# A change to a kernel

A Trainium2 kernel in raw Bass. Each change is traced through the code before it is run; then its result is given, and at the end why.

## The inputs

From the reference program:

~~~python
D_MODEL = 1024
BATCH = 1
SEQ = 512
DEPTH = 2
DEC_BATCH = 8
DEC_SEQ = 4
PAST_LEN = 512
PAGE_SIZE = 128
N_MIXERS = 2
N_ATTN_LAYERS = (DEPTH + 1) // 2
N_REC_LAYERS = DEPTH // 2
N_HEADS = 16
HEAD_DIM = D_MODEL // N_HEADS
KV_GROUPS = 2
HEADS_PER_GROUP = N_HEADS // KV_GROUPS
CMP_BLOCK = 32
CMP_STRIDE = 16
CMP_HIDDEN = 256
SEL_BLOCK = 64
SEL_TOPK = 16
WINDOW = 512
Q_BLOCK = 64
NSA_Q_COLS = N_HEADS * HEAD_DIM
NSA_KV_COLS = 6 * KV_GROUPS * HEAD_DIM
NSA_IN_COLS = NSA_Q_COLS + NSA_KV_COLS + 3 * N_HEADS
ATTN_SCALE = HEAD_DIM ** -0.5
FORCE_SCORE = 1e6
NEG_INF = -1e30
D_RNN = D_MODEL
RG_BLOCKS = 4
RG_BLOCK_DIM = D_RNN // RG_BLOCKS
RG_CONV = 4
RG_C = 8.0
D_FF = 3 * D_MODEL
FFN_CONV = 3
D_PLE = 256
ALPHA = (2 * DEPTH) ** 0.25
BETA = (8 * DEPTH) ** -0.25
LN_EPS = 1e-5
kernel_name = 'nsa_rglru_convffn_hybrid_step'
~~~

The reference program's inputs, by name, type and shape:

~~~text
x_prompt: float32 [1, 512, 1024]
x_sample: float32 [8, 4, 1024]
cache_nsa_kv: float32 [1, 40, 128, 4, 2, 64]
cache_nsa_win: float32 [1, 8, 512, 2, 2, 64]
state_rglru_h: float32 [1, 8, 1024]
state_rglru_conv: float32 [1, 8, 3, 1024]
state_ffn_conv: float32 [2, 8, 2, 6144]
page_table: int32 [8, 4]
p_prompt: float32 [2, 1, 512, 256]
p_sample: float32 [2, 8, 4, 256]
nsa_w_in: float32 [1, 1024, 1840]
nsa_w_out: float32 [1, 1024, 1024]
nsa_cmp_pe: float32 [1, 2, 32, 64]
nsa_cmp_w1: float32 [1, 2, 32, 64, 256]
nsa_cmp_b1: float32 [1, 2, 256]
nsa_cmp_w2: float32 [1, 2, 256, 64]
rg_w_in: float32 [1, 1024, 2048]
rg_conv_w: float32 [1, 4, 1024]
rg_conv_b: float32 [1, 1024]
rg_gate_a_w: float32 [1, 4, 256, 256]
rg_gate_a_b: float32 [1, 1024]
rg_gate_x_w: float32 [1, 4, 256, 256]
rg_gate_x_b: float32 [1, 1024]
rg_lambda: float32 [1, 1024]
rg_w_out: float32 [1, 1024, 1024]
ffn_w_up: float32 [2, 1024, 6144]
ffn_conv_w: float32 [2, 3, 6144]
ffn_conv_b: float32 [2, 6144]
ffn_w_down: float32 [2, 3072, 1024]
ln_mix_g: float32 [2, 1024]
ln_mix_b: float32 [2, 1024]
ln_ffn_g: float32 [2, 1024]
ln_ffn_b: float32 [2, 1024]
ple_w_proj: float32 [2, 256, 1024]
ple_w_gate: float32 [2, 1024, 1024]
~~~

## The kernel

This version passes the check below. Parts that the changes do not touch are left out, as marked.

~~~python
from contextlib import ExitStack
import numpy as np
import concourse.bass as bass
from concourse import mybir
F32 = mybir.dt.float32
F32R = mybir.dt.float32r
BF16 = mybir.dt.bfloat16
I32 = mybir.dt.int32
ALU = mybir.AluOpType
ACT = mybir.ActivationFunctionType
AX_X = mybir.AxisListType.X
P = 128
D = 1024
KT = D // P
SEQ = 512
NB, NS = 8, 4
HALF = 272
HP = 256
TOK = 2 * HALF
# ... lines 20 to 22 left out
NJ = 8
PAGES = 4
NC = 31
SCALE = HD ** -0.5
NEG = -1e30
ALPHA = 4 ** 0.25
EPS = 1e-5
FT = 24
THIRD = 8
CH = KT * P
OPW = 4624
OPR = OPW // 8
# ... lines 35 to 42 stand in the diff
    taker, pair, bank, last_user = [], [], [], []
    piece, load_after, slot_of, turn_of, load_order = [], [], [], [], []
    turns, slot_freed = [0] * 4, [None] * 4
    where, piece_at = {}, {}
# ... lines 47 to 53 left out
    def new_piece(kind, at):
        piece.append((kind, at))
# ... lines 56 to 60 left out
    def item(who, p, its_banks, pieces):
        o = len(taker)
        taker.append(who)
        pair.append(p)
        bank.append(its_banks)
        for c in pieces:
            last_user[c] = o
        return o
    def plain(name, tiles, takers, chunks_of, pair_of=None):
# ... lines 70 to 72 left out
        for _ in range(n_chunks):
# ... lines 74 to 78 left out
        for n in range(tiles):
            p = pair_of(n) if pair_of else len(taker) % 2
            item(takers(n), p, (2 * p, 2 * p + 1), [base + c for c in chunks_of(n)])
    def crossed(name):
        first_piece[name], first_item[name] = len(piece), len(taker)
        for d in range(2):
            slots = (2, 3, next_slot(), next_slot())
            c = [chunk(slot) for slot in slots]
            if d == 0:
                load_order[-2:-2] = c[0:2]
                load_order.extend(c[2:4])
# ... lines 90 to 108 stand in the diff
    plain("w_out", 8, lambda n: "dve", one)
    for layer in (0, 1):
        if layer == 1:
# ... lines 112 to 117 left out
        for t in range(3):
            plain(f"up{layer}{t}", 16, lambda n: "act", one, lambda n: (1, 0, 2, 3)[n % 4])
            if t in CROSSED:
# ... lines 121 to 127 left out
    before = [sorted({x for b in bank[o] for x in [max((x for x in range(o) if b in bank[x]), default=None)] if x is not None})
              for o in range(len(bank))]
# ... lines 130 to 132 left out
 SLOT_OF, TURN_OF, WHERE, PIECE_AT) = plan()
N_CHUNKS, N_PIECES = len(SLOT_OF), len(PIECE)
RAWS, SLOTS, AHEAD = 2, 4, 3
def taken(o):
    return TAKER[o], sum(1 for t in TAKER[:o + 1] if t == TAKER[o])
# ... lines 138 to 150 left out
def build(nc, a, outs):
    ctx = ExitStack()
    with ctx:
        def sb(name, cols, dt=F32, parts=P):
            return ctx.enter_context(nc.sbuf_tensor(name, [parts, cols], dt))
        def sem(name):
            return ctx.enter_context(nc.semaphore(name))
# ... lines 158 to 160 left out
        HI, LO = sb("HI", SLOTS * CH, F32R), sb("LO", SLOTS * CH, F32R)
# ... lines 162 to 164 left out
        GL_AT = X_AT - 4 * OPW
        GH_AT = GL_AT - 4 * OPW
# ... lines 167 to 188 left out
        (CACHE, VM, KS, QS, KC, GT, GS, _, KT4, KR, XPR, VH_), at = carve(0, sizes)
        (_, W2, HPR, AT, _, GTC, _, HS), _ = carve(at, [128, 256, 128, 578, 30, TOK, 0, 1024])
# ... lines 191 to 199 left out
        (PB,), _ = carve(at, [2048])
# ... lines 201 to 213 left out
        LATER = [nc.alloc_sbuf_tensor_at(f"LATER{e}", [P, 96], F32, offset=GH_AT - 4 * 256 + 384 * e)[:, :] for e in range(2)]
# ... lines 215 to 219 left out
        (PP, SQ, RS, LT), at_ln = carve(0, [KT * TOK, 2 * TOK, TOK, 2 * TOK])
        at_taps = NA - (9 * U + 3 * HALF + 48 * 34)
        (EXT, CV, G1, PR_EVEN, ST, CS), _ = carve(at_taps, [4 * U, 4 * U, U, 3 * HALF, 48 * 16, 48 * 18])
        (MP, _, DELTA, PRAW), _ = carve(at_ln, [TOK, TOK, TOK, 2 * TOK])
        XS2 = over("XS2", ARENA_AT, at_ln + TOK, TOK)
        BLOCK, TRIO = 4 * P, 3 * HALF
        (TF, PR_ODD, SUMS, MORE), at_end = carve(4 * TRIO, [4 * TRIO, TOK, 2 * BLOCK, 2 * CH])
# ... lines 227 to 235 stand in the diff
        (REC, RR, VV, REXT, RCV, RTM, LAST), _ = carve(0, [KT * TOK, KT * TOK, KT * TOK, 2 * UR, UR, 2 * TOK, 8 * 36])
        GB = nc.alloc_sbuf_tensor_at("GB", [P, KT * TOK], F32, offset=GL_AT)[:, :]
        def t3(ap, n=KT):
            return ap.rearrange("p (k t) -> p k t", k=n)
        X3, PP3, REC3, RR3, VV3, GB3 = t3(X[:, :]), t3(PP), t3(REC), t3(RR), t3(VV), t3(GB)
        XH3, XL3 = t3(XH[:, 0:KT * TOK]), t3(XL[:, 0:KT * TOK])
        GH3, GL3 = t3(GH[:, 0:KT * TOK]), t3(GL[:, 0:KT * TOK])
        OPERANDS = ((XH, XL, XH3, XL3), (GH, GL, GH3, GL3))
# ... lines 244 to 254 left out
        def product_halves(p):
            if p % 2:
                return halves(PR_ODD)
            return PR_EVEN.rearrange("p (s t) -> p s t", s=3)[:, 0:3:2, :]
        def banks(o):
            b = 2 * PAIR[o]
            return PS[:, b:b + 2, 0:HALF]
# ... lines 262 to 268 stand in the diff
        act_chain, dve_chain, pool_chain = sem("act_chain"), sem("dve_chain"), sem("pool_chain")
        phase_end = sem("phase_end")
        x_back = sem("x_back")
# ... lines 272 to 296 left out
        delta_ready, x_biased = sem("delta_ready"), sem("x_biased")
# ... lines 298 to 302 left out
        prod_done = sem("prod_done")
# ... lines 304 to 313 left out
        PROD0 = (2, 2 + 24 + 8 + 2)
# ... lines 315 to 396 left out
            def did(self, ins):
                self.n += 1
                ins.then_inc(self.s, 1)
            def sync(self):
                self.eng.wait_ge(self.s, self.n)
        def wait_taken(eng, o):
            who, n = taken(o)
            eng.wait_ge(act_took if who == "act" else dve_took, n)
        def up_item(layer, m):
            return O0[f"up{layer}{m // 16}"] + m % 16
        def down_item(layer, t, n):
            return O0[f"down{layer}{t}"] + n
        def product_item(layer, t, d, step, q):
            return WHERE[f"down{layer}{t}", d, step, q]
        def product_piece(layer, t, d, step, q):
            return PIECE_AT[f"down{layer}{t}", d, step, q]
        def product_bank(o):
# ... lines 414 to 423 stand in the diff
            return FIRST_BLOCK[n]
        def at_phase(eng, n):
            eng.wait_ge(phase_end, 3 * n)
            if n == 1:
                eng.wait_ge(tr_done, 2)
            elif n == 2:
                eng.wait_ge(ot_done, 2)
            elif n == 3:
                eng.wait_ge(tile_done, O0["rec"])
        def landed(eng, c):
            eng.wait_ge(raw_landed[SLOT_OF[c]], 16 * TURN_OF[c])
        def nth(c):
            return sum(1 for kind, _ in PIECE[:c + 1] if kind == PIECE[c][0])
        def split_source(c):
            kind, at = PIECE[c]
            return SUMS if kind == "sums" else RAW_HOME[SLOT_OF[at]]
        def split_hi(act, c):
            kind, at = PIECE[c]
# ... lines 442 to 444 left out
            elif kind == "main":
                act.wait_ge(s4_summed, nth(c))
            elif kind == "sums":
                act.wait_ge(s1_summed, 2 * nth(c))
            else:
                act.wait_ge(s3_summed, nth(c))
            if c >= SLOTS:
                act.wait_ge(tile_done, LAST_USER[c - SLOTS] + 1)
            nc.scalar.activation(HI[:, s * CH:(s + 1) * CH], split_source(c), ACT.Copy).then_inc(hi_ready, 1)
        def split_lo(dve, c):
            s = c % SLOTS
            dve.wait_ge(hi_ready, c + 1)
            nc.vector.tensor_tensor(LO[:, s * CH:(s + 1) * CH], split_source(c),
                                    HI[:, s * CH:(s + 1) * CH].bitcast(F32), ALU.subtract).then_inc(lo_ready, 1)
        class Splits:
            def __init__(self, eng, fn):
                self.eng, self.fn, self.c, self.cap = eng, fn, 0, N_PIECES
            def after(self, o, more=0):
                self.upto(min((USED_UP[o] if o >= 0 else 0) + AHEAD + more, self.cap))
            def upto(self, c):
                while self.c < c:
                    if self.c < N_PIECES:
                        self.fn(self.eng, self.c)
                    self.c += 1
        block = ctx.enter_context(nc.Block())
        @block.sync
        def _(sp):
            W = a["w_stream"]
            def load(c):
                sp.dma_start(RAW_HOME[SLOT_OF[c]], W[c * P:(c + 1) * P, :]).then_inc(raw_landed[SLOT_OF[c]], 16)
# ... lines 475 to 479 left out
            for c in LOAD_ORDER[RAWS:]:
                if LOAD_AFTER[c] is not None:
                    sp.wait_ge(lo_ready, LOAD_AFTER[c] + 1)
# ... lines 483 to 506 left out
        def _(pool):
# ... lines 508 to 555 left out
            pool.wait_ge(act_took, 7)
            gsc = a["gate_scratch"]
            with nc.allow_non_contiguous_dma(reason="48 gates per sampled token, 4 bytes each"):
                for h in range(2):
                    for bs in range(4 * NS):
                        rows = gsc[h].rearrange("(b j s) r -> b s j r", b=4, j=NJ)[bs // NS, bs % NS]
                        pool.dma_start(rows, GTC[0:48, h * HALF + HP + bs:h * HALF + HP + bs + 1]).then_inc(gate_dma, 16)
# ... lines 563 to 594 left out
            def tail(layer, ph):
# ... lines 596 to 599 left out
                def first_tap(t, n):
# ... lines 601 to 610 left out
                    pool.wait_ge(prod_done, 8 * t + (PROD0[layer] + n // 2 - 1))
                    g.tensor_copy(CS[:, 144 * t + 18 * f:144 * t + 18 * f + 2], e[:, SEQ:SEQ + 2]).then_inc(pool_chain, 1)
                    g.tensor_copy(CS[:, 144 * t + 18 * f + 2:144 * t + 18 * f + 18].rearrange("p (b c) -> p b c", b=NB),
# ... lines 614 to 693 stand in the diff
                chain.n += 2 * 48
                chain.sync()
                pool.dma_start(outs["ffn_conv"][layer], CS[:, :]).then_inc(out_dma, 16)
# ... lines 697 to 708 left out
        def _(act):
# ... lines 710 to 737 left out
            for n in range(15):
                act.wait_ge(tile_done, n + 1)
# ... lines 740 to 749 left out
                elif n == 6:
                    s.activation(halves(GTC[0:48, :]), o[0:48, :, :], ACT.Sigmoid).then_inc(act_took, 1)
                else:
# ... lines 753 to 755 left out
                    chain.did(s.activation(QF[:, j, :].rearrange("p (h t) -> p h t", h=2), o[:, :, 0:HP], ACT.Copy,
                                           scale=SCALE))
# ... lines 758 to 773 left out
            def q_hi(at):
                for j in range(at, at + 4, 2):
                    for gg in range(2):
                        rows = slice(64 * gg, 64 * gg + 64)
# ... lines 778 to 888 left out
            def sample_exps(v):
                u = 64 + v
                nm, _, sm, _ = maxima(v)
# ... lines 892 to 929 left out
            def centred(idx, o0, layer=None):
                def part(k):
                    if k < FUSED:
                        act.wait_ge(d_ready, FUSED * idx + k + 1)
                    else:
                        act.wait_ge(dve_took, taken(o0 + k)[1])
                    if layer is not None:
                        s.activation(with_params(OPERANDS[1 - layer][0])[:, k, :, 0:HALF], halves(X3[:, k, :]), ACT.Copy,
                                     scale=par(f"ln_mg{layer}", k)).then_inc(dg_hi, 1)
                    s.activation(SQ8[k], X3[:, k, :], ACT.Square).then_inc(sq_ready, 1)
                for k in range(KT):
                    if k == 7:
                        part(7)
                    act.wait_ge(tile_done, o0 + k + 1)
                    splits.after(o0 + k)
                    if k == 2:
                        act.wait_ge(shift_done, idx + 1)
                        s.activation(halves(MP), PS[:, 4:6, 0:HALF], ACT.Copy, scale=4.0).then_inc(shift_took, 1)
# ... lines 948 to 954 left out
            def root(idx):
                act.wait_ge(v_ready, idx + 1)
                s.activation(RS, LT[:, 0:TOK], ACT.Abs_reciprocal_sqrt).then_inc(r0_ready, 1)
# ... lines 958 to 960 left out
            def tail(layer):
                if layer == 0:
                    s.activation(SMALL[:, 508:509], SMALL[:, 1:2], ACT.Copy).then_inc(mid_hi, 1)
                ah, _, ah3, _ = OPERANDS[layer]
                _, _, bh3, _ = OPERANDS[1 - layer]
                up0 = up_item(layer, 0)
                nb = 48 * layer
                def tap_source(m):
# ... lines 969 to 971 left out
                    act.wait_ge(tile_done, o + 1)
# ... lines 973 to 980 left out
                    s.activation(es[:, :, :, 2:6], src[:, :, HP:HALF].rearrange("p h (b s) -> p h b s", b=4),
                                 ACT.Identity, bias=bias).then_inc(act_took, 1)
                def gelu(p):
                    n = 2 * (p % 8)
                    act.wait_ge(ext_free, EXT0[layer] + 2 * p + 1)
                    act.wait_ge(prod_done, PROD0[layer] + p)
                    s.activation(G1[:, 0:UO], CV[:, (n % 4) * U:(n % 4) * U + UO], ACT.Gelu_apprx_tanh).then_inc(gelu_done, 1)
                def product_hi(p):
                    act.wait_ge(prod_done, PROD0[layer] + p + 1)
                    if p // 8 in CROSSED and p % 2 == 0:
                        act.wait_ge(t1_sum, 4 * crossed_before(layer, p // 8) + p % 8 // 2 + 1)
                        s.activation(bh3[:, p % 8, :], PR_EVEN[:, 0:TOK], ACT.Copy).then_inc(mid_hi, 1)
                    else:
                        s.activation(halves(bh3[:, p % 8, :]), product_halves(p), ACT.Copy).then_inc(mid_hi, 1)
                def operand_hi(t, j):
# ... lines 996 to 1006 stand in the diff
                splits.after(up0)
                tap_source(0)
# ... lines 1009 to 1020 left out
                for t in range(3):
                    for n in range(16):
# ... lines 1023 to 1025 left out
                        if t == 0 and n < 9:
                            act.wait_ge(tile_done, o + 1)
# ... lines 1028 to 1032 left out
                        if t == 0:
                            if n == 6:
                                gelu(1)
                                product_hi(1)
                            else:
                                if n in highs:
                                    product_hi(highs[n])
# ... lines 1040 to 1042 left out
                            if n >= 12:
                                for k in (2 * n - 24, 2 * n - 23):
                                    act.wait_ge(in_lo, IN_COUNT[f"ln1_{layer}"] + k + 1)
                                    s.activation(X3[:, k, :], X3[:, k, :], ACT.Identity, bias=par(f"ln_mb{layer}", k)).then_inc(x_biased, 1)
                        elif n == 15:
                            pass
                        elif n % 2:
# ... lines 1050 to 1070 stand in the diff
                idx = 2 * layer + 1
                centred(idx, down_item(layer, 2, 0))
                def proj(k):
                    o = O0[f"proj{layer}"] + k
                    act.wait_ge(tile_done, o + 1)
# ... lines 1076 to 1079 left out
                    s.activation(halves(PP3[:, k, :]), banks(o), ACT.Copy).then_inc(act_took, 1)
# ... lines 1081 to 1095 left out
                for k in range(KT):
                    o = O0[f"gate{layer}"] + k
                    if layer == 1 and k == 7:
                        act.wait_ge(y_ready, 14)
                        act.wait_ge(last_half, 1)
                        s.activation(LT[:, TOK:TOK + HALF], banks(o)[:, 0, :], ACT.Sigmoid).then_inc(last_gate, 1)
                        act.wait_ge(tile_done, o + 1)
                        s.activation(LT[:, TOK + HALF:2 * TOK], banks(o)[:, 1, :], ACT.Sigmoid).then_inc(act_took, 1)
                        continue
                    act.wait_ge(tile_done, o + 1)
                    if k >= 2:
                        act.wait_ge(y_ready, 8 * layer + k - 1)
                    s.activation(halves(LT[:, (k % 2) * TOK:(k % 2 + 1) * TOK]), banks(o), ACT.Sigmoid)\
                        .then_inc(act_took, 1)
                    splits.after(o)
                    if layer == 0:
                        act.wait_ge(y_ready, k + 1)
                        s.activation(XH3[:, k, :], X3[:, k, :], ACT.Copy).then_inc(in_hi, 1)
                        if k == 3:
                            act.wait_ge(lam_ready, 1)
                            s.activation(SMALL[:, 40:48], SMALL[:, 40:48], ACT.Exp, scale=-1.0).then_inc(sp_ready, 1)
# ... lines 1117 to 1119 left out
            for n in range(8):
                o = O0["rec"] + n
                act.wait_ge(tile_done, o + 1)
# ... lines 1123 to 1201 left out
        def _(dve):
# ... lines 1203 to 1251 left out
            def q_lo(at):
                for j in range(at, at + 4, 2):
                    for gg in range(2):
                        dve.wait_ge(q_split, j + gg + 1)
                        rows, other = slice(64 * gg, 64 * gg + 64), slice(64 - 64 * gg, 128 - 64 * gg)
# ... lines 1257 to 1279 left out
            for n in range(8):
# ... lines 1281 to 1283 left out
                if n % 2:
# ... lines 1285 to 1288 left out
                    rows = lambda ap: ap.rearrange("p (r c) -> p r c", c=32)
# ... lines 1290 to 1305 left out
                if n == 3:
                    q_lo(0)
                    dve.wait_ge(w2_took, 1)
                    for gg in range(2):
                        rows = slice(64 * gg, 64 * gg + 64)
# ... lines 1311 to 1321 left out
                if n == 5:
                    dve.wait_ge(qk_hi, 4)
                    for gg in range(2):
                        rows = slice(64 * gg, 64 * gg + 64)
# ... lines 1326 to 1430 left out
            def sample_max(x):
                u = 64 + x
                nm, nm2, _, _ = maxima(x)
# ... lines 1434 to 1458 left out
            def sample_scales(x):
                _, _, sums, sc = maxima(x)
# ... lines 1461 to 1468 left out
            def sample_sum(x):
                hb, gg = x // 2, x % 2
                _, _, _, sc = maxima(x)
# ... lines 1472 to 1518 left out
            def residual(o, k, scale):
                dve.wait_ge(tile_done, o + 1)
                dve.wait_ge(dve_took, taken(o)[1] - 1)
                v.scalar_tensor_tensor(out=halves(X3[:, k, :]), in0=halves(X3[:, k, :]), scalar=scale,
                                       in1=banks(o), op0=ALU.mult, op1=ALU.add).then_inc(dve_took, 1)
# ... lines 1524 to 1658 left out
            def tail(layer):
                _, _, ah3, al3 = OPERANDS[layer]
                ah, al = OPERANDS[layer][0:2]
                _, _, bh3, bl3 = OPERANDS[1 - layer]
# ... lines 1663 to 1720 left out
                def product(p):
# ... lines 1722 to 1727 left out
                    if p >= 2:
                        thirds = crossed_before(layer, (p - 2) // 8) + ((p - 2) // 8 in CROSSED)
                        pairs = 4 * thirds - (3 - (p - 2) % 8 // 2 if (p - 2) // 8 in CROSSED else 0)
                        dve.wait_ge(t_sum, 3 * pairs)
                    chain.did(v.tensor_tensor(out[:, :, 0:HP], G1[:, 0:SEQ].rearrange("p (h t) -> p h t", h=2),
                                              cv[:, 0:SEQ].rearrange("p (h t) -> p h t", h=2), ALU.mult))
                    v.tensor_tensor(out[:, :, HP:HALF].rearrange("p h (b s) -> p h b s", b=4),
                                    seqs(G1), seqs(CV[:, (n % 4) * U:(n % 4 + 1) * U]), ALU.mult).then_inc(prod_done, 1)
                def product_lo(p):
                    dve.wait_ge(mid_hi, MID_COUNT[f"ffn{layer}"] + p + 1)
                    dve.wait_ge(prod_done, PROD0[layer] + p + 1)
                    if p // 8 in CROSSED and p % 2 == 0:
                        sub_lo(bl3[:, p % 8, :], PR_EVEN[:, 0:TOK], bh3[:, p % 8, :], mid_lo)
                    else:
                        sub_lo(halves(bl3[:, p % 8, :]), product_halves(p), halves(bh3[:, p % 8, :]), mid_lo)
                def operand_lo(t, j):
# ... lines 1744 to 1792 stand in the diff
                            splits.after(up0 + lead[n])
                        taps(16 * t + n)
                        if n == 15 and t in CROSSED:
# ... lines 1796 to 1824 stand in the diff
                centred(idx, down_item(layer, 2, 0), 1.0)
                for k in range(2):
# ... lines 1827 to 1858 left out
                for k in range(KT):
                    o = O0[f"gate{layer}"] + k
                    lt = LT[:, (k % 2) * TOK:(k % 2 + 1) * TOK]
                    if layer == 1 and k == 7:
                        for h, (gate, at, done) in enumerate(((last_gate, 1, y_half), (act_took, taken(o)[1], y_ready))):
# ... lines 1864 to 1866 left out
                            v.scalar_tensor_tensor(out=half(X3[:, k, :], h), in0=half(X3[:, k, :], h),
                                                   scalar=par(f"ln_fb{layer}", k), in1=half(PP3[:, k, :], h),
                                                   op0=ALU.add, op1=ALU.add).then_inc(done, 1)
                        continue
                    dve.wait_ge(act_took, taken(o)[1])
# ... lines 1872 to 1897 left out
            for n in range(8):
# ... lines 1899 to 1916 left out
                for h in range(2):
                    rows = RCV[:, SEQ + 3 + 28 * h:SEQ + 31 + 28 * h].rearrange("p (b c) -> p b c", b=4)[:, :, 0:4]
# ... lines 1919 to 2018 left out
        def _(pe):
            mm, tr = nc.tensor.matmul, nc.tensor.transpose
# ... lines 2021 to 2066 left out
            for n in range(8):
# ... lines 2068 to 2074 left out
                for m in range(8):
                    for w, parts in ((wt(HI, c, m), (h_, l_)), (wt(LO, c, m), (h_,))):
                        for x in parts:
                            first, last = m == 0 and x is h_ and len(parts) == 2, m == 7 and len(parts) == 1
# ... lines 2079 to 2196 left out
            def other_scores(x):
                hb, gg = x // 2, x % 2
                rows = slice(64 * gg, 64 * gg + 64)
# ... lines 2200 to 2331 left out
            def tail(layer):
# ... lines 2333 to 2335 left out
                def operand(step, j):
                    if step in ("p1", "p2", "p3", "p5"):
                        h = 1 if step in ("p3", "p5") else 0
                        at = slice(h * HALF, (h + 1) * HALF)
                        k = 2 * j + (1 if step in ("p2", "p3") else 0)
                        return bh3[:, k, at], bl3[:, k, at]
                    at = j * TRIO + {"p6": 0, "p7": 1, "p4": 2}[step] * HALF
                    return TH[:, at:at + HALF], TL[:, at:at + HALF]
                def one_product(t, d, step, q, js=range(4)):
                    o, c = product_item(layer, t, d, step, q), product_piece(layer, t, d, step, q)
                    if js[0] == 0:
                        ready(o, c)
                    for j in js:
                        if step in ("p1", "p2", "p3", "p5"):
                            pe.wait_ge(mid_lo, 8 * t + mid0 + 2 * j + (2 if step in ("p2", "p3") else 1))
                        else:
                            pe.wait_ge(t_lo, 4 * crossed_before(layer, t) + j + 1)
                        at = (c % SLOTS) * CH + (q * BLOCK + j * P if step == "p5" else
# ... lines 2354 to 2362 stand in the diff
                for t in range(3):
                    up = O0[f"up{layer}{t}"], C0[f"up{layer}{t}"]
                    for n in range(16):
# ... lines 2366 to 2368 left out
                        elif m == 3:
# ... lines 2370 to 2376 left out
                    if t in CROSSED:
                        one_product(t, 0, "p1", 0)
                        one_product(t, 0, "p1", 1)
# ... lines 2380 to 2387 stand in the diff
                        continue
                    o0, c0 = O0[f"down{layer}{t}"], C0[f"down{layer}{t}"]
                    for n, ks in ((0, range(7)), (1, range(4)), (0, (7,)), (1, range(4, 8))):
# ... lines 2391 to 2554 left out
~~~

## The check

Each version is built for the chip and then run in the instruction-level simulator with its race detector on. The run must end, and the outputs must be finite and agree with the reference within bounds. A version can fail by a data race, a semaphore race, a deadlock, NaN or inf, wrong values, a read of memory that it has not written, or a refusal by the build. The simulator fills memory that was never written with NaN and refuses most reads of bytes that still belong to an earlier tile. The race detector takes semaphore waits and drains, with what follows from them, as order. Queue order serves between TensorE's matmuls and transposes, except in the row-tile case below; on another engine it does not order a compute instruction's write after an earlier compute instruction's read, whatever the distance. It also counts as data races, when nothing orders them, two engines on one PSUM bank and 32-partition quadrant, reads included; two matmuls from different row tiles of one tiling mode into one bank and quadrant; and two Pool instructions in which different Q7 cores both read or both write the same 16 partitions, the cores being counted from each operand's start partition. A wait on an engine's compute instruction covers its earlier compute instructions. Most reads of SBUF or PSUM bytes last written under another tensor's name are refused, padding included.

## Change 1, to the kernel above

~~~diff
--- before.py
+++ after.py
@@ -35,8 +35,12 @@
 CUT = 288
 IN_TILES = ["kcmp", "vcmp", "ksel", "vsel", "kwin", "vwin", "gate"] + ["q"] * 8
 CROSSED = (0, 1)
-STEPS = (("p1", 0), ("p1", 1), ("p2", 0), ("p2", 1), ("p3", 0), ("p3", 1), ("p5", 0), ("p5", 1),
-         ("p6", 0), ("p6", 1), ("p7", 0), ("p4", 0), ("p7", 1), ("p4", 1))
+STEPS = (("p1", 0), ("p1", 1), ("p2", 0), ("p2", 1), ("p5", 0), ("p5", 1), ("p6", 0), ("p6", 1),
+         ("p3", 0), ("p7", 0), ("p7", 1), ("p3", 1), ("p4", 0), ("p4", 1))
+SUM_OF = {"p1": 0, "p6": 0, "p7": 0, "p4": 0, "p2": 1, "p5": 2, "p3": 2}
+OPENS = ("p1", "p2", "p5")
+SUM_BANKS = (((2, 3), (0, 1), (4, 5)), ((6, 7), (0, 1), (2, 3)))
+INTO = {"p1": (0, 0), "p2": (0, 0), "p5": (1, 1), "p6": (0, 1), "p3": (0, 1), "p7": (1, 1), "p4": (1, 0)}
 PIECE_OF = {"p1": "first", "p2": "first", "p3": "main", "p6": "main", "p5": "sums", "p7": "lower", "p4": "lower"}
 def plan():
     first_piece, first_item, first_chunk = {}, {}, {}
@@ -90,19 +94,18 @@
             else:
                 load_order.extend((c[0], c[2], c[1], c[3]))
             at = {}
-            for kind, pairs in (("first", (0, 1)), ("main", (0, 1)), ("sums", (None,)), ("lower", (0, 1))):
+            for kind, pairs in (("first", (0, 1)), ("sums", (None,)), ("main", (0, 1)), ("lower", (0, 1))):
                 for q in pairs:
                     at[kind, q] = new_piece(kind, None if q is None else c[2 * q + (kind == "lower")])
                     if kind == "main":
                         slot_freed[slots[2 * q]] = at[kind, q]
                     elif kind == "lower":
                         slot_freed[slots[2 * q + 1]] = at[kind, q]
-            for i, (step, q) in enumerate(STEPS):
+            for step, q in STEPS:
                 kind = PIECE_OF[step]
                 x = at[kind, None if kind == "sums" else q]
                 piece_at[name, d, step, q] = x
-                where[name, d, step, q] = item("act" if step == "p1" else "dve", None,
-                                               ((2, 3, 0, 1, 4, 5, 6, 7)[(14 * d + i) % 8],), [x])
+                where[name, d, step, q] = item("dve", None, (SUM_BANKS[d][SUM_OF[step]][q],), [x])
     one = lambda n: [n]
     plain("w_in", 15, lambda n: "act", one)
     plain("cmp", 8, lambda n: "dve" if n % 2 else "act", one)
@@ -227,9 +230,6 @@
         assert at_end <= at_taps, (at_end, at_taps)
         TH, TL = over("TH", ARENA_AT, 0, 4 * TRIO), over("TL", ARENA_AT, 4 * TRIO, 4 * TRIO)
         RAW_HOME = [RAW[:, 0:CH], RAW[:, CH:2 * CH], MORE[:, 0:CH], MORE[:, CH:2 * CH]]
-        SPARE = [nc.alloc_sbuf_tensor_at(f"SPARE{i}", [P, HALF], F32, offset=GH_AT + 4 * ((i - 2) * OPW + KT * TOK))[:, :]
-                 for i in range(4)]
-        FIRST_SUM, SECOND_SUM = (SPARE[0], SPARE[2]), (SPARE[1], SPARE[3])
         SQ8 = [PP[:, k * TOK:(k + 1) * TOK] for k in range(KT)]
         EV = (SQ[:, 0:TOK], SQ[:, TOK:2 * TOK])
         XSUM_ = LT[:, TOK:2 * TOK]
@@ -262,7 +262,7 @@
         raw_landed = [sem(f"raw_landed{i}") for i in range(4)]
         s1_summed, s2_summed, s3_summed, s4_summed = (sem("s1_summed"), sem("s2_summed"), sem("s3_summed"),
                                                       sem("s4_summed"))
-        t1_sum, t_sum, t_hi, t_lo, x_added = sem("t1_sum"), sem("t_sum"), sem("t_hi"), sem("t_lo"), sem("x_added")
+        t1_sum, t_sum, t_hi, t_lo = sem("t1_sum"), sem("t_sum"), sem("t_hi"), sem("t_lo")
         hi_ready, lo_ready = sem("hi_ready"), sem("lo_ready")
         tile_done = sem("tile_done")
         act_took, dve_took = sem("act_took"), sem("dve_took")
@@ -414,10 +414,7 @@
             return PS[:, BANK[o][0], 0:HALF]
         def x_half(k, h):
             return X3[:, k, h * HALF:(h + 1) * HALF]
-        sums_split_at = ((8, 11, 13), (5, 9, 13), (5, 9, 13))
-        X_ORDER = ((0, 0, 0), (1, 0, 0), (0, 0, 1), (1, 0, 1), (0, 1, 1), (0, 1, 0), (1, 1, 1), (1, 1, 0))
-        def x_added_by(layer, t, d, q, row, h):
-            return max(0, 8 * (2 * crossed_before(layer, t) + d) + X_ORDER.index((q, row, h)) + 1)
+        sums_split_at = (5, 9, 13)
         def crossed_before(layer, t):
             return len(CROSSED) * layer + sum(1 for x in CROSSED if x < t)
         def transposed(n):
@@ -614,80 +611,9 @@
                                   es[:, :, 4:6]).then_inc(pool_chain, 1)
                     g.tensor_scalar(cv, e[:, 0:UO], par(f"conv{layer}", col), par(f"conv{layer}", col + 3), ALU.mult, ALU.add)\
                         .then_inc(tap0_done, 1)
-                def second_less_first(t, j):
-                    done = 4 * crossed_before(layer, t) + j
-                    pool.wait_ge(prod_done, PROD0[layer] + 8 * t + 2 * j + 1)
-                    g.tensor_tensor(PR_EVEN[:, HALF:2 * HALF], PR_EVEN[:, 2 * HALF:3 * HALF], PR_EVEN[:, 0:HALF], ALU.subtract)\
-                        .then_inc(t1_sum, 1)
-                    pool.wait_ge(t1_sum, done + 1)
-                def operand_sums(t, j):
-                    done = 3 * (4 * crossed_before(layer, t) + j)
-                    at = lambda i: TF[:, j * TRIO + i * HALF:j * TRIO + (i + 1) * HALF]
-                    pool.wait_ge(prod_done, PROD0[layer] + 8 * t + 2 * j + 2)
-                    g.tensor_tensor(at(0), PR_ODD[:, HALF:TOK], PR_EVEN[:, HALF:2 * HALF], ALU.subtract).then_inc(t_sum, 1)
-                    g.tensor_tensor(at(1), PR_ODD[:, HALF:TOK], PR_EVEN[:, 2 * HALF:3 * HALF], ALU.subtract).then_inc(t_sum, 1)
-                    pool.wait_ge(t_sum, done + 1)
-                    g.tensor_tensor(at(2), at(0), PR_ODD[:, 0:HALF], ALU.subtract).then_inc(t_sum, 1)
-                def rows(t, d, q):
-                    upper = RAW_HOME[SLOT_OF[PIECE[product_piece(layer, t, d, "p1", q)][1]]]
-                    lower = RAW_HOME[SLOT_OF[PIECE[product_piece(layer, t, d, "p7", q)][1]]]
-                    return [r.rearrange("p (k e c) -> p e k c", k=4, e=2) for r in (upper, lower)]
-                def pairs_before(t, d, q):
-                    return 4 * crossed_before(layer, t) + 2 * d + q
-                def s1(t, d, q):
-                    upper, lower = rows(t, d, q)
-                    landed(pool, PIECE[product_piece(layer, t, d, "p7", q)][1])
-                    if d or t or layer:
-                        name = (layer, t, 0) if d else (layer, t - 1, 1) if t else (layer - 1, CROSSED[-1], 1)
-                        pool.wait_ge(lo_ready, product_piece(*name, "p5", 0) + 1)
-                    g.tensor_tensor(SUMS[:, q * BLOCK:(q + 1) * BLOCK].rearrange("p (k c) -> p k c", k=4), lower[:, 0], lower[:, 1],
-                                    ALU.add).then_inc(s1_summed, 1)
-                def s3(t, d, q):
-                    upper, lower = rows(t, d, q)
-                    landed(pool, PIECE[product_piece(layer, t, d, "p1", q)][1])
-                    g.tensor_tensor(lower[:, 0], upper[:, 0], lower[:, 0], ALU.subtract).then_inc(s3_summed, 1)
-                def s2(t, d, q):
-                    upper, _ = rows(t, d, q)
-                    pool.wait_ge(lo_ready, product_piece(layer, t, d, "p1", q) + 1)
-                    pool.wait_ge(s1_summed, pairs_before(t, d, q) + 1)
-                    g.tensor_tensor(upper[:, 0], SUMS[:, q * BLOCK:(q + 1) * BLOCK].rearrange("p (k c) -> p k c", k=4), upper[:, 0],
-                                    ALU.subtract).then_inc(s2_summed, 1)
-                def s4(t, d, q):
-                    upper, _ = rows(t, d, q)
-                    pool.wait_ge(s2_summed, pairs_before(t, d, q) + 1)
-                    g.tensor_tensor(upper[:, 1], upper[:, 1], upper[:, 0], ALU.subtract).then_inc(s4_summed, 1)
-                def next_sums(t):
-                    s1(t, 1, 0)
-                    s3(t, 1, 0)
-                    s2(t, 1, 0)
-                    s4(t, 1, 0)
-                    s1(t, 1, 1)
-                    s3(t, 1, 1)
-                    s2(t, 1, 1)
-                    s4(t, 1, 1)
                 for t in range(3):
                     for n in range(16):
                         first_tap(t, n)
-                        if t not in CROSSED:
-                            continue
-                        if n % 4 == 2:
-                            second_less_first(t, n // 4)
-                        elif n and n % 4 == 0:
-                            operand_sums(t, n // 4 - 1)
-                        if n == 12:
-                            s1(t, 0, 0)
-                            s3(t, 0, 0)
-                        elif n == 13:
-                            s2(t, 0, 0)
-                            s4(t, 0, 0)
-                            s1(t, 0, 1)
-                        elif n == 14:
-                            s3(t, 0, 1)
-                            s2(t, 0, 1)
-                            s4(t, 0, 1)
-                    if t in CROSSED:
-                        operand_sums(t, 3)
-                        next_sums(t)
                     if t == CROSSED[-1]:
                         pool.wait_ge(lo_ready, product_piece(layer, t, 1, "p4", 0) + 1)
                         pool.dma_start(PRAW[:, :], a["p"][layer]).then_inc(p_landed, 16)
@@ -996,11 +922,6 @@
                     done = 4 * crossed_before(layer, t) + j
                     act.wait_ge(t_sum, 3 * done + 3)
                     s.activation(TH[:, j * TRIO:(j + 1) * TRIO], TF[:, j * TRIO:(j + 1) * TRIO], ACT.Copy).then_inc(t_hi, 1)
-                def first_product(t, d, q):
-                    o = product_item(layer, t, d, "p1", q)
-                    act.wait_ge(tile_done, o + 1)
-                    act.wait_ge(x_added, x_added_by(layer, t, d - 1, q, 1, 0))
-                    s.activation(FIRST_SUM[q], product_bank(o), ACT.Copy).then_inc(act_took, 1)
                 delta(2 * layer)
                 root(2 * layer)
                 hi = lambda k: normal_hi(2 * layer, k, ah3, in_hi, par(f"ln_mb{layer}", k))
@@ -1050,21 +971,19 @@
                             gelu(8 * t + n // 2)
                         elif n:
                             product_hi(8 * t + n // 2 - 1)
-                        if t in CROSSED and n in sums_split_at[t]:
-                            operand_hi(t, sums_split_at[t].index(n))
-                    if t not in CROSSED:
-                        product_hi(8 * t + 7)
-                        continue
-                    for d in range(2):
-                        first_product(t, d, 0)
-                        first_product(t, d, 1)
-                        if d == 0:
-                            product_hi(8 * t + 7)
-                        for step, q in STEPS[2:]:
-                            o = product_item(layer, t, d, step, q)
-                            splits.upto(IN_A_ROW[o] + SLOTS)
-                            if d == 0 and step == "p2" and q == 0:
-                                operand_hi(t, 3)
+                        if t in CROSSED and n in sums_split_at:
+                            operand_hi(t, sums_split_at.index(n))
+                    product_hi(8 * t + 7)
+                    if t in CROSSED:
+                        for d in range(2):
+                            for step, q in STEPS:
+                                splits.upto(IN_A_ROW[product_item(layer, t, d, step, q)] + SLOTS)
+                                if (d, step, q) == (0, "p1", 1):
+                                    operand_hi(t, 3)
+                    elif t < 2:
+                        for n in range(8):
+                            act.wait_ge(tile_done, down_item(layer, t, n) + 1)
+                            splits.after(down_item(layer, t, n))
                 chain.n += 48
                 act.wait_ge(p_landed, 16 * (layer + 1))
                 s.activation(ah[:, 0:2 * TOK], PRAW, ACT.Copy).then_inc(ph_ready, 1)
@@ -1744,49 +1663,60 @@
                     dve.wait_ge(t_hi, 4 * crossed_before(layer, t) + j + 1)
                     at = slice(j * TRIO, (j + 1) * TRIO)
                     sub_lo(TL[:, at], TF[:, at], TH[:, at], t_lo)
-                def into_x(t, d, q, row, h, o, last=True, sign=ALU.add):
+                def second_less_first(t, j):
+                    dve.wait_ge(prod_done, PROD0[layer] + 8 * t + 2 * j + 1)
+                    v.tensor_tensor(PR_EVEN[:, HALF:2 * HALF], PR_EVEN[:, 2 * HALF:3 * HALF], PR_EVEN[:, 0:HALF], ALU.subtract)\
+                        .then_inc(t1_sum, 1)
+                def operand_sums(t, j):
+                    at = lambda i: TF[:, j * TRIO + i * HALF:j * TRIO + (i + 1) * HALF]
+                    dve.wait_ge(prod_done, PROD0[layer] + 8 * t + 2 * j + 2)
+                    dve.wait_ge(t1_sum, 4 * crossed_before(layer, t) + j + 1)
+                    v.tensor_tensor(at(0), PR_ODD[:, HALF:TOK], PR_EVEN[:, HALF:2 * HALF], ALU.subtract).then_inc(t_sum, 1)
+                    v.tensor_tensor(at(1), PR_ODD[:, HALF:TOK], PR_EVEN[:, 2 * HALF:3 * HALF], ALU.subtract).then_inc(t_sum, 1)
+                    dve.wait_ge(t_sum, 3 * (4 * crossed_before(layer, t) + j) + 1)
+                    v.tensor_tensor(at(2), PR_ODD[:, 0:HALF], at(0), ALU.subtract).then_inc(t_sum, 1)
+                def rows(t, d, q):
+                    upper = RAW_HOME[SLOT_OF[PIECE[product_piece(layer, t, d, "p1", q)][1]]]
+                    lower = RAW_HOME[SLOT_OF[PIECE[product_piece(layer, t, d, "p7", q)][1]]]
+                    return [r.rearrange("p (k e c) -> p e k c", k=4, e=2) for r in (upper, lower)]
+                def sums_of_rows(q):
+                    return SUMS[:, q * BLOCK:(q + 1) * BLOCK].rearrange("p (k c) -> p k c", k=4)
+                def pairs_before(t, d, q):
+                    return 4 * crossed_before(layer, t) + 2 * d + q
+                def s1_s3(t, d, q):
+                    upper, lower = rows(t, d, q)
+                    landed(dve, PIECE[product_piece(layer, t, d, "p7", q)][1])
+                    if d or crossed_before(layer, t):
+                        name = (layer, t, 0) if d else (layer, CROSSED[CROSSED.index(t) - 1], 1) if t != CROSSED[0] else \
+                            (layer - 1, CROSSED[-1], 1)
+                        dve.wait_ge(lo_ready, product_piece(*name, "p5", 0) + 1)
+                    v.tensor_tensor(sums_of_rows(q), lower[:, 0], lower[:, 1], ALU.add).then_inc(s1_summed, 1)
+                    landed(dve, PIECE[product_piece(layer, t, d, "p1", q)][1])
+                    dve.wait_ge(s1_summed, pairs_before(t, d, q) + 1)
+                    v.tensor_tensor(lower[:, 0], upper[:, 0], lower[:, 0], ALU.subtract).then_inc(s3_summed, 1)
+                def s2_s4(t, d, q):
+                    upper, _ = rows(t, d, q)
+                    dve.wait_ge(lo_ready, product_piece(layer, t, d, "p1", q) + 1)
+                    dve.wait_ge(s3_summed, pairs_before(t, d, q) + 1)
+                    v.tensor_tensor(upper[:, 0], sums_of_rows(q), upper[:, 0], ALU.subtract).then_inc(s2_summed, 1)
+                    dve.wait_ge(s2_summed, pairs_before(t, d, q) + 1)
+                    v.tensor_tensor(upper[:, 1], upper[:, 1], upper[:, 0], ALU.subtract).then_inc(s4_summed, 1)
+                touched = set()
+                def one_product(t, d, step, q):
+                    o = product_item(layer, t, d, step, q)
+                    row, h = INTO[step]
                     k = 4 * d + 2 * q + row
                     if t == 0:
                         dve.wait_ge(x_biased, KT * layer + k + 1)
-                    else:
-                        dve.wait_ge(x_added, 16 * crossed_before(layer, t))
-                    ins = v.scalar_tensor_tensor(out=x_half(k, h), in0=x_half(k, h), scalar=1.0 if t else ALPHA,
-                                                 in1=product_bank(o), op0=ALU.mult, op1=sign)
-                    if last:
-                        ins.then_inc(dve_took, 1)
-                    else:
-                        chain.did(ins)
-                def one_product(t, d, step, q):
-                    o = product_item(layer, t, d, step, q)
-                    bank, a_, b_ = product_bank(o), FIRST_SUM[q], SECOND_SUM[q]
+                    scale = 1.0 if t or (k, h) in touched else ALPHA
+                    touched.add((k, h))
                     dve.wait_ge(tile_done, o + 1)
-                    if step == "p2":
-                        into_x(t, d, q, 0, 0, o)
-                    elif step == "p3":
-                        into_x(t, d, q, 0, 1, o)
-                    elif step == "p5":
-                        wait_taken(dve, product_item(layer, t, d, "p1", q))
-                        dve.wait_ge(x_added, x_added_by(layer, t, d - 1, q, 1, 1))
-                        v.tensor_tensor(b_, a_, bank, ALU.add).then_inc(dve_took, 1)
-                    elif step == "p6":
-                        wait_taken(dve, product_item(layer, t, d, "p5", q))
-                        chain.did(v.tensor_tensor(b_, b_, bank, ALU.add))
-                        dve.wait_ge(x_added, x_added_by(layer, t, d, q, 0, 0))
-                        v.tensor_tensor(a_, a_, bank, ALU.add).then_inc(dve_took, 1)
-                    elif step == "p7":
-                        into_x(t, d, q, 1, 1, o, last=False)
-                        wait_taken(dve, product_item(layer, t, d, "p6", q))
-                        v.tensor_tensor(a_, a_, bank, ALU.add).then_inc(dve_took, 1)
-                    else:
-                        into_x(t, d, q, 1, 0, o, sign=ALU.subtract)
-                def x_add(t, d, step, q):
-                    row, h, what = {"p2": (0, 0, FIRST_SUM), "p6": (0, 1, SECOND_SUM), "p7": (1, 1, SECOND_SUM),
-                                    "p4": (1, 0, FIRST_SUM)}[step]
-                    if step == "p2":
-                        wait_taken(dve, product_item(layer, t, d, "p1", q))
-                    wait_taken(dve, product_item(layer, t, d, step, q))
-                    at = x_half(4 * d + 2 * q + row, h)
-                    v.tensor_tensor(at, at, what[q], ALU.add).then_inc(x_added, 1)
+                    if (step, q) == ("p1", 0):
+                        dve.wait_ge(dve_took, taken(o)[1] - 1)
+                    elif step not in OPENS or step == "p2":
+                        wait_taken(dve, product_item(layer, t, d, {"p2": "p1", "p6": "p1", "p3": "p6", "p7": "p5", "p4": "p7"}[step], q))
+                    v.scalar_tensor_tensor(out=x_half(k, h), in0=x_half(k, h), scalar=scale, in1=product_bank(o), op0=ALU.mult,
+                                           op1=ALU.add).then_inc(dve_took, 1)
                 for t in range(3):
                     for n in range(16):
                         if t == 0 and n in lead:
@@ -1796,29 +1726,44 @@
                             product(8 * t + 7)
                         if t or n >= 9:
                             splits.after(up_item(layer, 16 * t + n), more=1 if t in CROSSED and n >= 12 else 0)
-                        if n == 15 and t in CROSSED:
-                            pass
-                        elif n % 2:
+                        if n % 2 and not (n == 15 and t in CROSSED):
                             product(8 * t + n // 2)
-                        elif n:
+                        elif n and n % 2 == 0:
                             product_lo(8 * t + n // 2 - 1)
-                        if t in CROSSED and n in sums_split_at[t]:
-                            operand_lo(t, sums_split_at[t].index(n))
+                        if t not in CROSSED:
+                            continue
+                        if n % 4 == 1:
+                            second_less_first(t, n // 4)
+                        elif n % 4 == 3:
+                            operand_sums(t, n // 4)
+                        if n in sums_split_at:
+                            operand_lo(t, sums_split_at.index(n))
+                        if n in (12, 13):
+                            s1_s3(t, 0, n - 12)
+                        elif n == 14:
+                            s2_s4(t, 0, 0)
                     product_lo(8 * t + 7)
-                    if t not in CROSSED:
-                        continue
-                    for d in range(2):
-                        done = product_item(layer, t, d, "p1", 1)
-                        for step, q in STEPS[2:]:
-                            one_product(t, d, step, q)
-                            if step in ("p2", "p6", "p7", "p4"):
-                                x_add(t, d, step, q)
-                            splits.upto(IN_A_ROW[done] + SLOTS)
-                            done = product_item(layer, t, d, step, q)
-                            if d == 0 and step == "p3" and q == 1:
-                                operand_lo(t, 3)
-                        splits.upto(IN_A_ROW[done] + SLOTS)
-                dve.wait_ge(x_added, 16 * len(CROSSED) * (layer + 1))
+                    if t in CROSSED:
+                        s2_s4(t, 0, 1)
+                        for d in range(2):
+                            for step, q in STEPS:
+                                if (d, step, q) == (0, "p1", 1):
+                                    operand_lo(t, 3)
+                                one_product(t, d, step, q)
+                                splits.upto(IN_A_ROW[product_item(layer, t, d, step, q)] + SLOTS)
+                                if (d, step, q) == (0, "p7", 1):
+                                    s1_s3(t, 1, 0)
+                                elif (d, step, q) == (0, "p3", 1):
+                                    s2_s4(t, 1, 0)
+                                elif (d, step, q) == (0, "p4", 0):
+                                    s1_s3(t, 1, 1)
+                                elif (d, step, q) == (0, "p4", 1):
+                                    s2_s4(t, 1, 1)
+                    elif t < 2:
+                        for n in range(8):
+                            dve.wait_ge(x_biased, KT * layer + n + 1)
+                            residual(down_item(layer, t, n), n, 1.0 if t else ALPHA)
+                            splits.after(down_item(layer, t, n))
                 dve.wait_ge(ph_ready, layer + 1)
                 sub_lo(al[:, 0:2 * TOK], PRAW, ah[:, 0:2 * TOK], pl_ready)
                 idx = 2 * layer + 1
@@ -2354,9 +2299,9 @@
                                                  (2 * j + (1 if step in ("p2", "p3", "p4") else 0)) * P)
                         w = slice(at, at + P)
                         xh, xl = operand(step, j)
-                        mm(product_bank(o), HI[:, w], xh, start=j == 0, stop=False)
-                        mm(product_bank(o), HI[:, w], xl, start=False, stop=False)
-                        ins = mm(product_bank(o), LO[:, w], xh, start=False, stop=j == 3)
+                        mm(product_bank(o), HI[:, w], xh, start=j == 0 and step in OPENS, stop=False, skip_group_check=True)
+                        mm(product_bank(o), HI[:, w], xl, start=False, stop=False, skip_group_check=True)
+                        ins = mm(product_bank(o), LO[:, w], xh, start=False, stop=j == 3, skip_group_check=True)
                     if js[-1] == 3:
                         ins.then_inc(tile_done, 1)
                 pe.wait_ge(gb_ready, 2 * layer + 2)
@@ -2380,8 +2325,7 @@
                         for js in (range(3), range(3, 4)):
                             one_product(t, 0, "p2", 0, js)
                             one_product(t, 0, "p2", 1, js)
-                            one_product(t, 0, "p3", 0, js)
-                        for step, q in STEPS[5:]:
+                        for step, q in STEPS[4:]:
                             one_product(t, 0, step, q)
                         for step, q in STEPS:
                             one_product(t, 1, step, q)
~~~

### Trace

1. Hunks in the diff's order.
- Constants: STEPS is reordered. SUM_OF, OPENS, SUM_BANKS and INTO are new.
- plan(): the piece order becomes first, sums, main, lower. Every product item goes to "dve", in a bank chosen by its sum.
- SPARE, FIRST_SUM, SECOND_SUM, x_added and X_ORDER go. `sums_split_at` goes from one triple per third to `(5, 9, 13)` for all.
- Pool: operand sums and weight sums leave.
- ACT: first_product goes, operand_hi is called at the new n, and splits follow STEPS.
- DVE: it gains second_less_first, operand_sums, s1_s3 and s2_s4. Products are added straight into X.
- PE: `start=j == 0 and step in OPENS`, and the d=0 order changes to p1, p2, then STEPS[4:].

2. Do the products still form the right sums? Bank sum 0 holds p1, then p1+p6, then p1+p6+p7, then that plus p4. These go to (0,0), (0,1), (1,1) and (1,0). Sum 1 is p2, into (0,0). Sum 2 is p5 into (1,1), then p5+p3 into (0,1). Formerly p4 was subtracted. Now `at(2)` is `PR_ODD[:, 0:HALF] - at(0)`, the opposite sign, and it is added. The algebra agrees.

3. Is PSUM accumulation legal across DVE reads? For d=0, sum 0 sits in banks 2 and 3, sum 1 in 0 and 1, sum 2 in 4 and 5. For d=1 they are 6 and 7, 0 and 1, 2 and 3. Each open sum has a bank to itself, so the `start` of p1, p2 or p5 clears no other sum's bits. The Trainium skill's PSUM page allows a synchronised read of a partial sum, and a matmul without the first flag then adds. `before` names the last earlier item on the bank; the body of `ready` that would wait for it is left out.

4. X scaling for t=0: `touched` makes the first addition to each (k, h) use ALPHA. For k=0 the first is p1 on (0,0), p6 on (0,1), p5 on (1,1) and p4 on (1,0). Each of the four halves is scaled once. The waits inside one_product put p2 after p1, p3 after p6 and p7 after p5, so repeated writes of one half are ordered.

5. Weight sums on DVE. s3 overwrites lower[:, 0], which s1 reads; `dve.wait_ge(s1_summed, pairs_before(t, d, q) + 1)` closes that. s2 overwrites upper[:, 0] after s3 reads it; the s3_summed wait closes that. s4 waits for s2. The SUMS rewrite at d=1 waits for lo_ready of the p5 piece, and each s2 was completed by the wait before its s4. No race appears here.

6. Operand sums on DVE, in t=0. At n=1: product(0), second_less_first(0). At n=3: product(1), then operand_sums(0), which has
`dve.wait_ge(prod_done, PROD0[layer] + 8 * t + 2 * j + 2)`.
With layer 0 and j=0 this is prod_done >= 4, which is product(1)'s increment. Its three t_sum increments therefore follow product(1). The PR_EVEN middle is rewritten at n=5, after a wait on product(2), which covers the earlier DVE reads.

7. What does product(1) need? It reads `G1[:, 0:SEQ]`, written by ACT's gelu(1). The product's opening lines, which should hold its gelu_done wait, are left out. Without one, product(1) would race with gelu in a version that passes. Also, product_hi(1) follows gelu(1) in ACT's program.

8. Where is gelu(1) on ACT? In t=0 the printed branch is
`if n == 6: gelu(1); product_hi(1)`.
So gelu(1) is issued in ACT's iteration 6 of the first third, later than in the other thirds, where odd n issues `gelu(8 * t + n // 2)`.

9. Does operand_hi come before it? The new lines
`if t in CROSSED and n in sums_split_at: operand_hi(t, sums_split_at.index(n))`
stand after the whole t chain, inside the n loop, so t=0 runs them too. 0 is in CROSSED and `5 in (5, 9, 13)`, so ACT at t=0, n=5 calls operand_hi(0, 0). That does `act.wait_ge(t_sum, 3 * done + 3)` with done=0, so t_sum >= 3.

10. Can t_sum reach 3? Only operand_sums(0, 0) supplies the first three. It waits for prod_done 4, that is product(1), which takes gelu(1)'s G1. gelu(1) sits in ACT's iteration n=6, behind the wait in n=5. ACT waits for DVE, DVE for ACT. The former triple for t=0 was `(8, 11, 13)`, whose first entry lies after n=6; the change drops that offset. For t=1, `(5, 9, 13)` is harmless, since gelu(9) is issued at n=3.

11. Is there any escape? The t_sum semaphore has no other incrementer: Pool's operand_sums is removed. Layer 0, t=0 starts with t_sum at 0, so earlier counts cannot satisfy the wait. A semaphore wait on ACT holds the later instructions of its stream. The cycle is certain on every schedule.

12. Remaining place: split order between the halves. With B the first piece of a third, the d=0 pieces are B to B+6, and d=1 has first at B+7 and B+8, sums at B+9. On DVE at (0, p4, 0), `splits.upto(IN_A_ROW[...] + SLOTS)` comes before `s1_s3(t, 1, 1)`. If IN_A_ROW counts pieces finished through that item, it is B+6, and the limit B+10 includes the sums piece. Its split_hi waits for s1_summed of `2 * nth(c)` = 4, while only 3 have been issued. That would be a second cycle. IN_A_ROW's definition is left out; if it counts only pieces finished before the item, the split comes one step later and closes. This stays a possibility, and is met later than step 10 in any case.

13. Weighing: the PSUM sums, signs, scaling and same-engine orders hold on the printed lines. The fault met first is in the first crossed third of layer 0: ACT's operand_hi at n=5 waits for sums that need gelu(1) from its own n=6. The forecast is a hang, with no earlier race or refusal seen.

Verdict before the run: it deadlocks (chance of passing: 4 in 100).

### Result

The version deadlocked.

~~~text
DeadlockException: Deadlock detected!
simulate(): machine quiescent with 9 timeline(s) still parked — deadlock:
  Core 0: ACT waits for DVE, DVE waits for ACT.
  Core 0: ACT is stuck at I-3710 (Activation, kernel.py:924): t_sum (Sem109) is 0 and must be >= 3. DVE I-6761 (TensorTensor, kernel.py:1674) would add 1, but comes 7 instructions after I-6749, where DVE is stuck; 47 more instructions would add to it.
  Core 0: DVE is stuck at I-6749 (TensorTensor, kernel.py:454): hi_ready (Sem112) is 40 and must be >= 41. ACT I-3714 (Activation, kernel.py:450) would add 1, but comes 2 instructions after I-3710, where ACT is stuck; 206 more instructions would add to it.
  Core 0: PL is stuck at I-1986 (EventSemaphore, just before kernel.py:609): act_took (Sem115) is 25 and must be >= 26. ACT I-3718 (Activation, kernel.py:907) would add 1, but comes 5 instructions after I-3710, where ACT is stuck; 153 more instructions would add to it.
  Core 0: SP is stuck at I-425 (DMACopy, kernel.py:471): lo_ready (Sem113) is 40 and must be >= 41. DVE I-6749 (TensorTensor, kernel.py:454) would add 1, but DVE is stuck at it; 206 more instructions would add to it.
  Core 0: PE is stuck at I-13454 (EventSemaphore, just before kernel.py:1981): lo_ready (Sem113) is 40 and must be >= 41. DVE I-6749 (TensorTensor, kernel.py:454) would add 1, but DVE is stuck at it; 206 mor
~~~

## Trying a fix

Steps 9 and 10 name it: `operand_hi(0, 0)` is ACT's I-3710, with `t_sum` 0 of 3. DVE stops earlier than forecast, at I-6749, needing `hi_ready` 41 from ACT's I-3714. Restore third 0's offsets; also place step 12's `s1_s3(t, 1, 1)` before the split of that sums piece.

~~~diff
--- before.py
+++ after.py
@@ -415,5 +415,5 @@
         def x_half(k, h):
             return X3[:, k, h * HALF:(h + 1) * HALF]
-        sums_split_at = (5, 9, 13)
+        sums_split_at = ((8, 11, 13), (5, 9, 13))
         def crossed_before(layer, t):
             return len(CROSSED) * layer + sum(1 for x in CROSSED if x < t)
@@ -972,6 +972,6 @@
                         elif n:
                             product_hi(8 * t + n // 2 - 1)
-                        if t in CROSSED and n in sums_split_at:
-                            operand_hi(t, sums_split_at.index(n))
+                        if t in CROSSED and n in sums_split_at[t]:
+                            operand_hi(t, sums_split_at[t].index(n))
                     product_hi(8 * t + 7)
                     if t in CROSSED:
@@ -1737,6 +1737,6 @@
                         elif n % 4 == 3:
                             operand_sums(t, n // 4)
-                        if n in sums_split_at:
-                            operand_lo(t, sums_split_at.index(n))
+                        if n in sums_split_at[t]:
+                            operand_lo(t, sums_split_at[t].index(n))
                         if n in (12, 13):
                             s1_s3(t, 0, n - 12)
@@ -1756,5 +1756,4 @@
                                 elif (d, step, q) == (0, "p3", 1):
                                     s2_s4(t, 1, 0)
-                                elif (d, step, q) == (0, "p4", 0):
                                     s1_s3(t, 1, 1)
                                 elif (d, step, q) == (0, "p4", 1):
~~~

At n=8 ACT has passed `gelu(1)`, so `operand_sums(0, 0)` can finish; 11 and 13 again match the first version. Moving `s1_s3(t, 1, 1)` to follow (0, "p3", 1) supplies both row sums before the split limit can reach the next sums piece. The risk left is the earlier sums piece at n=14, whose place among the unprinted ACT lines of third 0 is likely sound but unseen, and an unseen race on reused bytes. Chance of passing: 66 in 100.

The patched version passed the check.

The pass confirms that third 0's old offsets cure the hang. The same hunks keep third 1 at `(5, 9, 13)`; what is given up is one list for both thirds. No run tested the move of `s1_s3(t, 1, 1)` alone: its need is a guess at the left-out IN_A_ROW. Should that need not exist, the move only puts the sum earlier in DVE's order. The patched version was not run on a chip.

## Why change 1 failed

The deciding rule, from the code and the message: an engine stopped at a semaphore wait does not reach its later increments. Before the change, third 0's first offset let ACT go through n=6 and n=7 before its first operand_hi, so the split that DVE awaited was already issued. The waits are the program's own, so a chip would hang too; not run.

The trace in hindsight. The forecast was right, and steps 9 and 11 decide it: operand_hi at ACT n=5 is the blocked wait. The return edge differs from the report: steps 10 and 13 run it through gelu(1) at n=6, while DVE is parked earlier, at a split_lo that waits for a split_hi which the trace did not examine in this third. The gelu(1) edge rests on product's left-out opening lines and stays likely, not run. Step 4 gives all four halves to k=0; by `k = 4 * d + 2 * q + row` the two with row 1 belong to k=1. Its count of one scaling for each half holds.

Step 12's second cycle rests on the left-out IN_A_ROW and was not reached in the failing run. The patched version rules it out by calling `s1_s3(t, 1, 1)` after (0, "p3", 1), ahead of the splits of (0, "p4", 0). Its pass does not show whether the old place would have hung.

To carry over. When a wait moves earlier in an engine's program, check what that engine then issues only after it, and whether the engine it waits for needs any of that first. Here one list of loop positions moved the wait in the third with special ordering, ahead of the split_hi that DVE's split_lo awaits.
